# A change to a kernel

A Trainium2 kernel in raw Bass. Each change is traced through the code before it is run; then its result is given, and at the end why.

## The inputs

From the reference program:

~~~python
D_MODEL = 1024
BATCH = 1
SEQ = 512
DEPTH = 2
GRID_W = 64
EPS = 1e-6
A_HEADS = 8
A_KV_HEADS = 2
A_HEAD_DIM = 64
A_GROUP = A_HEADS // A_KV_HEADS
A_BLOCK = 128
ROPE_THETA = 10000.0
ROPE_FREQS = A_HEAD_DIM // 4
DN_HEADS = 8
DN_DK = 64
DN_DV = 64
DN_CONV_W = 5
DN_CHUNK = 64
D_FF = 2816
FFN_CONV_W = 3
N_BRANCH = 2
A_Q = A_HEADS * A_HEAD_DIM
A_KV = A_KV_HEADS * A_HEAD_DIM
DN_QK = DN_HEADS * DN_DK
DN_V = DN_HEADS * DN_DV
SPLIT_SIZES = (A_Q, A_KV, A_KV, DN_QK, DN_QK, DN_V, 2 * DN_HEADS, 2 * DN_HEADS, DN_V, N_BRANCH * D_MODEL)
N_IN = A_Q + 2 * A_KV + 2 * DN_QK + 2 * DN_V + 4 * DN_HEADS + N_BRANCH * D_MODEL
HEAD_DIM = 64
Q_BLOCK = 128
NSA_HEADS = 8
NSA_KV_GROUPS = 2
NSA_CMP_LEN = 32
NSA_CMP_STRIDE = 16
NSA_CMP_HIDDEN = 128
NSA_SEL_LEN = 64
NSA_SEL_TOPK = 16
NSA_WINDOW = 512
FORCE_SCORE = 1e9
NSA_WIDTH = NSA_HEADS * HEAD_DIM
NSA_KV_WIDTH = NSA_KV_GROUPS * HEAD_DIM
FOX_HEADS = 8
FOX_WIDTH = FOX_HEADS * HEAD_DIM
MEM_LEN = 256
MEM_HEADS = 4
def setup_inputs(seed=0):
    out = dict(first_inputs(seed))
    for name, value in second_inputs(seed + 1).items():
        if name != "x":
            out[name + "_2"] = value
    return out
def setup_inputs(seed=0):
    import zlib
    import numpy as np
    out = dict(_drawn_inputs(seed))
    spreads = {}
    factors = {'q_norm_g': 8.0,
     'k_norm_g': 8.0,
     'norm_g_2': 4.244,
     'mem_norm_g_2': 8.0,
     'nsa_q_norm_2': 8.0,
     'nsa_k_norm_2': 8.0,
     'cmp_pe_k_2': 8.0,
     'cmp_pe_v_2': 5.955,
     'fox_q_norm_2': 8.0,
     'fox_k_norm_2': 8.0,
     'mem_q_norm_2': 8.0,
     'mem_k_norm_2': 8.0}
    for name, (base, spread) in spreads.items():
        noise = np.random.default_rng([zlib.crc32(name.encode()), seed]).standard_normal(out[name].shape)
        drawn = base * np.exp(spread * noise) if base else spread * noise
        out[name] = jnp.asarray(drawn.astype(out[name].dtype))
    for name, factor in factors.items():
        out[name] = (out[name] * factor).astype(out[name].dtype)
    return out
~~~

## The kernel

This version passes the check below. Parts that the changes do not touch are left out, as marked.

~~~python
import numpy as np
import concourse.bass as bass
from concourse import mybir
from contextlib import ExitStack
import itertools
F32 = mybir.dt.float32
F32R = mybir.dt.float32r
BF16 = mybir.dt.bfloat16
ALU = mybir.AluOpType
ACT = mybir.ActivationFunctionType
X_AX = mybir.AxisListType.X
T = 512
# ... lines 13 to 33 left out
M_MT = 2
M_MTT = 8
M_ID = 14
# ... lines 37 to 41 left out
    same = (p // 64) == (n // 64)
# ... lines 43 to 52 left out
    row, c64 = p % 64, np.arange(64)[None, :]
# ... lines 54 to 84 left out
    row, col = (t // 64).astype(f32), (t % 64).astype(f32)
# ... lines 86 to 102 left out
def v8(a):
    return a.rearrange("p (b n) -> p b n", b=8)
# ... lines 105 to 109 left out
    def up(self, step, by=1):
        assert step not in self.behind, step
        self.value += by
        self.behind[step] = self.value
        return self.sem, by
# ... lines 115 to 120 left out
    def wait_ge(self, signal, value):
        if self.passed.get(id(signal), 0) < value:
            self.passed[id(signal)] = value
            self.e.wait_ge(signal.sem, value)
# ... lines 125 to 127 left out
        self.order, self.number, self.bank, self.tmp, self.marks = [], {}, {}, {}, {}
# ... lines 129 to 136 left out
class Program:
# ... lines 138 to 140 left out
    def up(self, name, *step):
        return self.k.named(name).up(step)
    def landed(self, name, *step):
        return self.k.named(name).up(step, 16)
    def at(self, name, *step):
        s = self.k.named(name)
        return s, 1 if self.k.counting else s.known[step]
# ... lines 148 to 152 left out
    def take(self, key):
        buffer, free = self.slots.pop(0)
        self.after(free)
        (self.k.bank if isinstance(self, Tensor) else self.k.tmp)[key] = buffer
        return buffer
# ... lines 158 to 160 left out
        self.k.bank[key] = buffer
# ... lines 162 to 170 left out
    def give(self, key, *free):
        buffer = (self.k.bank if isinstance(self, Tensor) else self.k.tmp)[key]
        self.slots.append((buffer, free))
    def bank(self, key):
        return self.k.bank.get(key, self.m.ps[0][:, :]) if self.k.counting else self.k.bank[key]
    def tmp(self, key):
        return self.k.tmp.get(key, self.m.tmp6[:, 0, :]) if self.k.counting else self.k.tmp[key]
# ... lines 178 to 190 left out
        self.made += 1
    def ahead(self, key, more=AHEAD):
        upto = min(self.k.number[key] + 1 + more, len(self.k.order))
# ... lines 194 to 200 stand in the diff
        beside(plugged(self.chain(l, 0), plug, (2, 3, 6, 7, 10, 11, 14, 15)), fill, 1, 1)
        for _ in fill:
            pass
        fill = gates()
        beside(plugged(units(1), plug, (4, 5, 21, 22)), fill, 5, 4)
# ... lines 206 to 211 stand in the diff
        items = [(l, "p", g, s3, j) for s3 in range(3) for j in js]
        return overlapped((self.project_begin(key, *inputs), self.project_end(key)) for key in items)
    def later(self, l, f, half):
        n = 2 * f + half
        n += 2 if n < 4 else 1 if n < 8 else 0
        return (l, "up", n // 2, n % 2)
    def raws(self, tag):
# ... lines 219 to 221 left out
        if kind == "two":
            return 2 + l, C2["norm"], lambda c: ("vec_x", ("two", 0), c) if l else ("vec_x", 1, "ffn", 2, c)
        return l, C1[kind], lambda c: ("vec_x", l, "mix", c) if kind == "ffn" else ("vec_x", 0, "ffn", 2, c)
def together(*parts, lag=0):
    live = list(parts)
    n = 0
    while live:
        for p in list(live):
            if n < lag * parts.index(p):
                continue
            if next(p, 1) == 1:
                live.remove(p)
        n += 1
def abreast(*parts):
    live = list(parts)
    while live:
        live = [p for p in live if next(p, 1) != 1]
        yield
def beside(main, fill, n, turns):
    left = 0
    for _ in main:
# ... lines 243 to 249 left out
    for _ in rest:
        pass
def plugged(steps, plug, turns):
    for n, _ in enumerate(steps):
# ... lines 254 to 256 left out
def delayed(steps, n):
    for _ in range(n):
        yield
    yield from steps
# ... lines 261 to 263 left out
        for _ in head:
# ... lines 265 to 269 left out
    for _ in steps:
        yield
        for _ in range(n - 1):
# ... lines 273 to 275 left out
    for _ in steps:
# ... lines 277 to 287 left out
class Memory:
    def __init__(self, nc, ctx):
# ... lines 290 to 296 left out
        self.half = [[sb(f"whi{i}", [128, 1024], F32R)[:, :], lower[:, i, :]] for i in range(TILES)]
        self.eps, self.one = sb("eps", [128, 1]), sb("one", [128, 1])
        self.valid = sb("valid", [128, 1])
        self.tmp6 = sb("tmp", [128, 7, T])
# ... lines 301 to 352 left out
        self.psum = ctx.enter_context(nc.psum_tensor("psum", [128, 8, 512], F32))
        self.ps = [self.psum[:, i, :] for i in range(8)]
# ... lines 355 to 359 left out
        self.slot = [[self.xb[:, 5 * n + i, :] for i in range(5)] for n in range(2)]
        self.cs = [self.tmp6[:, i, :] for i in (3, 4, 5)]
class Attn:
    def __init__(self, q, k, v, klen, causal, row, E, PT, made, base, tile, dv=64, clear=(), each=None, lag=2):
        self.q, self.k, self.v, self.klen, self.causal, self.row = q, k, v, klen, causal, row
# ... lines 365 to 367 left out
        self.units = [(i, p) for i in range(4) for p in range(self.np)]
    def o(self, bank, p, e):
        n = p if self.dv == 64 else 2 * p + e
# ... lines 371 to 376 stand in the diff
    return slice(i * 128, (i + 1) * 128)
def grid_attn(m, l):
    return Attn(lambda p, e, i: m.aq[half(e), p, tile(i)], lambda p, e, n: m.ak[half(e), 0:n],
                lambda p, e, c: m.av[:, c, half(e)], lambda i: 512, False, None, m.aE, m.aPT,
                [("vec_qk", (l, "q", 4), "out")], 0, 0, each=lambda p: ("vec_qk", (l, "q", p), "out"), clear=[("dma_spill", l)], lag=1)
def nsa_attn(m, l, b):
    return Attn(lambda p, e, i: m.bq[half(e), p, tile(i)], lambda p, e, n: m.bk[half(e), b, 0:n],
# ... lines 384 to 393 left out
class Tensor(Program):
    def mm(self, out, left, right, first, last):
        return self.e.matmul(out, left, right, start=first, stop=last, skip_group_check=True)
    def weights(self, key, src, kt, w=128):
# ... lines 398 to 404 left out
    def lin(self, key, src, kt, hi, lo, made, n=T, amid=None):
        whi, wlo = self.weights(key, src, kt)
        ps = self.take(key)
# ... lines 408 to 415 left out
    def lin_steps(self, key, src, kt, hi, lo, made, per, free=None):
        whi, wlo = self.weights(key, src, kt)
        n = self.used - 1
        ps = self.take(key)
# ... lines 420 to 447 left out
        ps = self.take((key, "T"))
# ... lines 449 to 453 left out
        ps = self.take(key)
# ... lines 455 to 462 left out
        ps = self.take((key, "T"))
# ... lines 464 to 472 left out
    def eight(self, ps, left, right, crossed=False):
        for b in range(8):
            for a in range(2):
                last = self.one(ps, left, right, a, b, crossed)
        return last
    def one(self, ps, left, right, a, b, crossed):
        pr, s = slice(64 * a, 64 * a + 64), slice(b * 64, (b + 1) * 64)
        to = slice(64 - 64 * a, 128 - 64 * a) if crossed else pr
        return self.mm(ps[to, s], left[pr, s], right[pr, s] if right is not None else self.m.cstm[pr, M_ID, :], True, True)
    def squares(self, tag, n=T):
        ps = self.take((tag, "sum"))
# ... lines 484 to 491 left out
        ps = self.take((tag, "sum"))
# ... lines 493 to 507 left out
    def qk(self, key, ones, n=T):
        self.give(key, ("act_qk", key, "sq"))
        self.sum_of(key, ones, n)
    def attention(self, tag, f):
        units, m, lag = f.units, self.m, f.lag
# ... lines 513 to 576 left out
        ps = self.take((tag, "F", i))
# ... lines 578 to 587 left out
    def layer1(self, l):
# ... lines 589 to 607 left out
        for _ in behind(first, rest, 8, LAG):
            pass
        f, A = grid_attn(m, l), ("A", l)
# ... lines 611 to 654 left out
        key = (l, "bd")
        yield from self.lin_narrow(key, self.d["wbd"][l], 8, hi, lo, ht, 32)
        self.give((key, "T"), ("vec_dn", key, "bd1"))
        for _ in range(6):
            yield
        ps = self.take((key, "cum"))
# ... lines 661 to 668 left out
        ps = self.take((key, "tot"))
# ... lines 670 to 675 left out
        l, _, g, s3, j = key
# ... lines 677 to 681 left out
        l, _, g, s3, j = key
# ... lines 683 to 704 left out
    def unit(self, l, g, jp, r):
        m, sc = self.m, self.m.sc
        X, Y, Pm, A, AT = m.slot[r]
        key, both = (l, g, jp, r), (l, g, jp)
        col = 8 * r + 4 * g + 2 * jp
        ps, pq = self.take((key, "g")), self.take((key, "gq"))
# ... lines 711 to 715 left out
        last.then_inc(*self.up("pe_unit", key, "g"))
# ... lines 717 to 719 left out
        last.then_inc(*self.up("pe_unit", key, "gq"))
# ... lines 721 to 724 left out
        if r == 0:
# ... lines 726 to 728 left out
            for t in range(2):
                for i in range(4):
                    for a in range(2):
                        for e in range(2):
# ... lines 733 to 773 stand in the diff
        self.give((key, "u"), ("act_unit", key, "u"))
        pw = [self.take((key, "w", a)) for a in range(2)]
        for i in range(4):
            for a in range(2):
                for e in range(2):
                    pr, at = slice(64 * a, 64 * a + 64), (4 * e + i) * 64
                    last = self.mm(pw[a][64 * e:64 * e + 64, i * 64:i * 64 + 64], A[pr, at:at + 64], Y[pr, at:at + 64], True, True)
        last.then_inc(*self.up("pe_unit", key, "w"))
# ... lines 782 to 790 stand in the diff
        order = [n for b, _ in self.slots for n in range(8) if b is m.ps[n]]
        pairs = sorted((n for n in range(4) if 2 * n in order and 2 * n + 1 in order), key=lambda n: max(order.index(2 * n), order.index(2 * n + 1)))
        self.k.bank[key, "pairs"] = pairs[0:3]
        for n, role in enumerate((0, 1, "o")):
            for e in range(2):
                self.claim((key, role, e), m.ps[2 * pairs[n] + e])
        for r in range(2):
            self.after([("act_unit", (l, g, 1, r), "w"), ("vec_unit", (l, g, 1, r), "w"), ("vec_unit", (l, g, 1, r), "q", 1)])
# ... lines 799 to 865 left out
    def layer2(self, l):
# ... lines 867 to 887 left out
        def silu_gate(s, c0, per=8):
# ... lines 889 to 911 left out
        two = lambda c: (L, ("fq", "fk")[c // 4], c % 4)
        values = self.lin_wide((L, "fv"), d["wfv"][l], hi, lo, ht, 4)
        for _ in behind(lambda c: self.lin(two(c), wt[l, 14 + c], 8, hi, lo, ht) if c < 8 else next(values),
                        lambda c: self.qk(two(c), K_BO) if c < 8 else None, 9):
            pass
        for _ in values:
# ... lines 918 to 920 left out
        for _ in behind(lambda c: self.lin((L, "mq", c), wt[l, 30 + c], 8, hi, lo, ht) if c < 4 else next(fill),
                        lambda c: self.qk((L, "mq", c), K_ONE) if c < 4 else None, 5):
            pass
        together(fill, self.attention(L, mem_attn(m, l)))
        for _ in merge(2, d["wbm"]):
# ... lines 926 to 933 left out
        key = (("B", l), "gf")
# ... lines 935 to 939 left out
        ps = self.take((key, "c"))
# ... lines 941 to 953 left out
        for _ in range(5):
# ... lines 955 to 1044 left out
class Scalar(Program):
    def f(self, out, src, func, **kw):
        if func == ACT.Ln:
            self.logs()
        elif func == ACT.Tanh:
            self.has_ln = False
        return self.e.activation(out, src, func, **kw)
# ... lines 1052 to 1059 left out
    def narrow(self, key, w, made=None):
# ... lines 1061 to 1127 left out
    def qk(self, key, made, gcol, dim, last, n=T, amid=None):
# ... lines 1129 to 1132 left out
    def qk_begin(self, key, made, gcol, n=T):
        ps = self.bank(key)[:, 0:n]
# ... lines 1135 to 1138 left out
    def qk_end(self, key, dim, last, n=T):
# ... lines 1140 to 1147 left out
    def turned(self, key, to, made=None):
        self.turned_begin(key, made)
        self.turned_end(key, to)
    def turned_begin(self, key, made=None):
# ... lines 1152 to 1210 left out
        for n, _ in enumerate(self.raw("in")):
# ... lines 1212 to 1217 left out
    def layer1(self, l):
# ... lines 1219 to 1226 left out
        more = [m.xb[:, n, :] for n in (5, 6, 7)]
# ... lines 1228 to 1247 left out
        for _ in behind(first, rest, 8, LAG):
# ... lines 1249 to 1286 left out
        for n, _ in enumerate(self.uppers(("ffn", l), hi)):
            self.ahead((l, "up", (n + 1) // 2, (n + 1) % 2))
        for n, (f0, nf) in enumerate(FGROUPS):
            for f in range(f0, f0 + nf):
                yg, yv, s = (m.ys[:, 3 * (f % 2) + i, :] for i in range(3))
                for half in range(2):
# ... lines 1293 to 1297 left out
                    self.f((yg, yv)[half], self.bank(key), ACT.Copy, scale=self.pcol[:, col:col + 1]).then_inc(*self.up("act_ffn", l, f, half, "y"))
# ... lines 1299 to 1305 left out
                self.f(m.ffa[:, 0, f - f0], s, ACT.Copy).then_inc(*self.up("act_ffn", l, f, "hi"))
# ... lines 1307 to 1313 left out
    def scalars(self, l):
        m, sc = self.m, self.m.sc
        key = (l, "bd")
# ... lines 1317 to 1319 left out
        both = (("lnb", "bd0", "b"), ("t", "bd1", "d"))
# ... lines 1321 to 1327 left out
        for dst, src, name in both:
            self.w.wait_ge(*self.at("act_dn", key, name, 1))
            self.f(sc[dst][:, :, :], sc[dst][:, :, :], ACT.Ln, bias=m.one[:, :]).then_inc(*self.up("act_dn", key, name, 2))
        for _ in range(6):
# ... lines 1332 to 1340 left out
    def project_begin(self, key):
        l, _, g, s3, j = key
# ... lines 1343 to 1348 left out
        self.f(y, self.bank(key), ACT.Copy, scale=self.pcol[:, col:col + 1]).then_inc(*self.up("act_proj", key, "y"))
        yield
        yield
    def project_end(self, key):
        m = self.m
        l, _, g, s3, j = key
# ... lines 1355 to 1358 left out
        if s3 == 2:
            yield
            self.w.wait_ge(*self.at("pe_proj", key, "T"))
            self.f(m.vtok[g][:, :, j * 128:(j + 1) * 128], v4(self.bank((key, "T"))), ACT.Copy).then_inc(*self.up("act_proj", key, "tok"))
# ... lines 1363 to 1377 left out
        if s3 == 1:
            self.w.wait_ge(*self.at("pe_proj", key, "T"))
            self.f(m.ktok[g][:, :, j * 128:(j + 1) * 128], v4(self.bank((key, "T"))), ACT.Copy).then_inc(*self.up("act_proj", key, "tok"))
        yield
    def unit(self, l, g, jp, r):
        m = self.m
        X, Y, Pm, A, AT = m.slot[r]
        key = (l, g, jp, r)
        yield
        self.w.wait_ge(*self.at("pe_unit", key, "gq"))
        self.f(AT, self.bank((key, "gq")), ACT.Exp).then_inc(*self.up("act_unit", key, "D"))
        yield
        self.w.wait_ge(*self.at("vec_unit", key, "a2"))
        self.f(Y, Y, ACT.Exp, scale=-1.0).then_inc(*self.up("act_unit", key, "Y"))
        yield
        self.w.wait_ge(*self.at("vec_unit", key, "a1"))
        self.f(X, X, ACT.Exp).then_inc(*self.up("act_unit", key, "X"))
# ... lines 1395 to 1406 stand in the diff
        to = m.u[:, r, :, :].rearrange("p i (j e d) -> p j e i d", j=2, e=2)[:, jp]
        self.f(to, self.bank((key, "u")).rearrange("p (e i d) -> p e i d", e=2, i=4), ACT.Copy).then_inc(*self.up("act_unit", key, "u"))
        self.w.wait_ge(*self.at("pe_unit", key, "w"))
# ... lines 1410 to 1418 stand in the diff
        o2 = self.pair(key, 2)
        for s in range(8):
            yield
            if s < 4:
                for r in range(2):
                    c = s if r == 0 else 7 - s
                    i, a = c // 2, c % 2
                    pr = slice(64 * a, 64 * a + 64)
                    self.w.wait_ge(*self.at("pe_chain", key, "o", s, r))
                    to = m.o[pr, i, 256 * g:256 * g + 256].rearrange("p (j e d) -> p e j d", j=2, e=2)
                    self.f(to, m.psum[pr, o2:o2 + 2, 0:128].rearrange("p e (j d) -> p e j d", j=2), ACT.Copy).then_inc(*self.up("act_chain", key, "o", s, r))
            yield
# ... lines 1431 to 1441 left out
    def plug(self, l):
        for name, c in PLUGGED:
# ... lines 1444 to 1449 left out
            if (name, c) == ("d", 7):
                self.w.wait_ge(*self.at("vec_attn", ("A", l), "o", 3))
# ... lines 1452 to 1464 left out
    def outputs(self, l):
# ... lines 1466 to 1471 left out
        for i in range(4):
            yield
            self.w.wait_ge(*self.at("vec_mix", l, "gated", i))
            self.f(m.odr[:, 0, :, i * 128:(i + 1) * 128], v4(self.tmp((l, "gated", i))), ACT.Copy).then_inc(*self.up("act_mix", l, "od", i))
# ... lines 1476 to 1486 left out
        more = [m.cE[:, :], m.cPT[:, :], m.cR[:, :]]
# ... lines 1488 to 1519 left out
        for _ in behind(lambda c: self.ahead((L, ("fq", "fk")[c // 4], c % 4)) if c < 8 else next(values),
                        lambda c: rest2(c) if c < 8 else None, 9):
            pass
        for _ in values:
# ... lines 1524 to 1528 left out
        for _ in behind(lambda c: self.ahead((L, "mq", c) if c < 4 else (L, "mg", 1, 0)),
                        lambda c: self.qk((L, "mq", c), self.prod((L, "mq", c)), C2["mq"], 128, "out") if c < 4 else next(fill), 5):
# ... lines 1531 to 1534 left out
        for _ in self.merge(l, 2):
# ... lines 1536 to 1547 left out
        key = (("B", l), "gf")
# ... lines 1549 to 1563 left out
        ps = self.bank((key, "c"))
# ... lines 1565 to 1686 left out
class Vector(Program):
    def tt(self, out, a, b, op):
        return self.e.tensor_tensor(out, a, b, op)
# ... lines 1690 to 1710 left out
    def scaled_in_place(self, key, tag, rows=128):
        ps = self.bank(key)[0:rows, :]
# ... lines 1713 to 1731 left out
    def qk(self, key, dst, scale, turned, n=T):
# ... lines 1733 to 1782 left out
        I, n = f.tile + i, 2 * f.np
# ... lines 1784 to 1808 left out
    def layer1(self, l):
# ... lines 1810 to 1832 left out
        for _ in behind(first, rest, 8, LAG):
            pass
        A, f = ("A", l), grid_attn(m, l)
# ... lines 1836 to 1878 left out
        for n, _ in enumerate(self.normal(("ffn", l))):
# ... lines 1880 to 1905 left out
    def scalars(self, l):
        m, sc = self.m, self.m.sc
        key = (l, "bd")
        over = lambda a: B(a[:, :, None], 2, 4)
# ... lines 1910 to 1914 left out
        self.tt(sc["bd1"][:, :, :], pv[:, 16:32], over(self.prow[:, 16:32]), ALU.add).then_inc(*self.up("vec_dn", key, "bd1"))
        yield
        self.w.wait_ge(*self.at("act_dn", key, "b", 2))
        self.stt(sc["lnb"][:, :, :], sc["bd0"][:, :, :], 0.0, sc["lnb"][:, :, :], ALU.min, ALU.subtract).then_inc(*self.up("vec_dn", key, "lnb"))
# ... lines 1919 to 1923 left out
        self.stt(sc["g"][:, :, :], sc["t"][:, :, :], -1.0, over(self.prow[:, 0:16]), ALU.mult, ALU.mult).then_inc(*self.up("vec_dn", key, "g"))
        for _ in range(5):
# ... lines 1926 to 1930 left out
        self.tt(sc["kd"][:, :, :], pg[:, 1], sc["gc"][:, :, :], ALU.subtract).then_inc(*self.up("vec_dn", key, "kd0"))
# ... lines 1932 to 1936 left out
        l, _, g, s3, j = key
# ... lines 1938 to 1941 left out
        ps, y = self.bank(key), self.tmp((key, "y"))
# ... lines 1943 to 1951 left out
        l, _, g, s3, j = key
# ... lines 1953 to 1966 left out
    def unit(self, l, g, jp, r):
        m, sc = self.m, self.m.sc
        X, Y, Pm, A, AT = m.slot[r]
        key, both = (l, g, jp, r), (l, g, jp)
        col = 8 * r + 4 * g + 2 * jp
        ident = B(m.cstm[:, M_ID, None, :], 1, 8)
# ... lines 1973 to 1977 left out
        self.w.wait_ge(*self.at("pe_unit", key, "g"))
        self.tt(v8(Pm), v8(self.bank((key, "g"))), each("gc"), ALU.subtract).then_inc(*self.up("vec_unit", key, "gd"))
        self.w.wait_ge(*self.at("vec_unit", key, "gd"))
        self.stt(v8(Y), v8(Pm), 0.0, each("lnb"), ALU.max, ALU.subtract).then_inc(*self.up("vec_unit", key, "a2"))
        self.tt(v8(X), v8(Pm), B(m.cstm[:, M_BU + r, None, :], 1, 8), ALU.min).then_inc(*self.up("vec_unit", key, "a1"))
        yield
        self.w.wait_ge(*self.at("vec_proj", (l, "p", g, 0, jp), "out"))
        self.w.wait_ge(*self.at("act_unit", key, "D"))
        self.tt(m.qd[:, r, jp, :], m.zs[g][:, 0, jp, :], AT, ALU.mult).then_inc(*self.up("vec_unit", key, "qd"))
        yield
        self.w.wait_ge(*self.at("act_unit", key, "Y"))
        self.w.wait_ge(*self.at("pe_unit", both, "kq"))
        for e in range(2):
            s = slice(256 * e, 256 * e + 256)
            self.tt(A[:, s], Y[:, s], self.bank((both, "kq", e))[:, 0:256], ALU.mult).then_inc(*self.up("vec_unit", key, "A", e))
        yield
        self.w.wait_ge(*self.at("act_unit", key, "X"))
        for e in range(2):
            s = slice(256 * e, 256 * e + 256)
# ... lines 1997 to 2005 stand in the diff
            if b == 1:
                self.w.wait_ge(*self.at("act_proj", (l, "p", g, 1, 1), "tok"))
                self.tt(e4(A), tok(m.ktok[g]), each4("bgc"), ALU.mult).then_inc(*self.up("vec_unit", key, "kb"))
# ... lines 2009 to 2015 stand in the diff
                self.tt(e4(X), tok(m.vtok[g]), each4("hb"), ALU.mult).then_inc(*self.up("vec_unit", key, "vb"))
            self.w.wait_ge(*self.at("pe_unit", key, "Y", b))
            self.tt(Y, Y, self.bank((key, "Y", b)), ALU.subtract).then_inc(*self.up("vec_unit", key, "Y", b))
            yield
        self.w.wait_ge(*self.at("pe_unit", key, "w"))
# ... lines 2021 to 2029 stand in the diff
        heads = lambda a: a.rearrange("p (j e d) -> p e j d", j=2, e=2)
        two = lambda a: a.rearrange("p (j d) -> p j d", j=2)
        each = lambda a: a.rearrange("p e (j d) -> p e j d", j=2)
        place = lambda s, r: ((s if r == 0 else 7 - s) // 2, (s if r == 0 else 7 - s) % 2)
        banks = [self.pair(key, n) for n in range(3)]
        for s in range(8):
            for r in range(2 if s > 0 else 0):
                i, a = place(s, r)
                pr = slice(64 * a, 64 * a + 64)
                us = heads(m.u[pr, r, i, :])
                self.w.wait_ge(*self.at("pe_chain", key, "w", s, r))
                self.tt(us, us, each(m.psum[pr, banks[r]:banks[r] + 2, 0:128]), ALU.subtract).then_inc(*self.up("vec_chain", key, "v", s, r))
            yield
            for r in range(2 if s < 7 else 0):
                if s == 0:
                    self.w.wait_ge(*self.at("pe_chain", key, "k", s, r))
                    self.e.tensor_copy(m.S[:, r, :, 0:64], two(m.psum[:, banks[r], 128:256])).then_inc(*self.up("vec_chain", key, "S", s, r))
                    continue
                self.w.wait_ge(*self.at("pool_chain", key, s, r))
                self.w.wait_ge(*self.at("pe_chain", key, "k", s, r))
                self.tt(m.S[:, r, :, 0:64], m.S[:, r, :, 64:128], two(m.psum[:, banks[r], 128:256]), ALU.add).then_inc(*self.up("vec_chain", key, "S", s, r))
            if s >= 4:
                for r in range(2):
                    i, a = place(s, r)
                    pr = slice(64 * a, 64 * a + 64)
                    to = heads(m.o[pr, i, 256 * g:256 * g + 256])
                    self.w.wait_ge(*self.at("act_chain", key, "o", 7 - s, 1 - r))
                    self.w.wait_ge(*self.at("pe_chain", key, "o", s, r))
                    self.tt(to, to, each(m.psum[pr, banks[2]:banks[2] + 2, 0:128]), ALU.add).then_inc(*self.up("vec_chain", key, "o", s, r))
            yield
# ... lines 2060 to 2078 left out
    def outputs(self, l):
        m = self.m
        self.w.wait_ge(*self.at("act_mix", l, "or"))
        self.e.tensor_scalar(m.rs4[:, :, :], m.rs4[:, :, :], 0.5, None, ALU.mult).then_inc(*self.up("vec_mix", l, "half"))
        self.w.wait_ge(*self.at("vec_mix", l, "half"))
        for i in range(4):
# ... lines 2085 to 2094 left out
            self.tt(m.odr[:, 1, :, sl], v4(f), m.odr[:, 0, :, sl].bitcast(F32), ALU.subtract).then_inc(*self.up("vec_mix", l, "od", i))
# ... lines 2096 to 2146 left out
        for _ in behind(lambda c: self.ahead((L, ("fq", "fk")[c // 4], c % 4) if c < 8 else ((L, "fv"), "w", 0)),
                        lambda c: rest2(c) if c < 8 else None, 9):
# ... lines 2149 to 2161 left out
        for _ in behind(lambda c: self.ahead((L, "mq", c) if c < 4 else (L, "mg", 1, 0)),
                        lambda c: self.qk((L, "mq", c), m.bq[:, c, :], 128.0 ** -0.5, None) if c < 4 else next(fill), 5):
# ... lines 2164 to 2170 left out
        for c, _ in enumerate(self.merge(l, 2)):
# ... lines 2172 to 2184 left out
        key = (("B", l), "gf")
# ... lines 2186 to 2207 left out
        for _ in range(6):
# ... lines 2209 to 2220 left out
    def hidden(self, l):
# ... lines 2222 to 2224 left out
        blocks = lambda a: a.rearrange("p (n a) -> p n a", a=16)
        self.e.memset(m.kcb[:, :, :], 0.0).then_inc(*self.up("vec_cmp", L, "kz"))
        self.e.memset(m.vc[:, :, :], 0.0).then_inc(*self.up("vec_cmp", L, "vz"))
        for which in range(2):
# ... lines 2229 to 2248 left out
            for g in range(2):
                src = slice(64 * g, 64 * g + 64)
                for half in range(2):
                    col = B(self.pcol[src, None, pe + 16 * half:pe + 16 * half + 16], 1, 31)
                    to = (K2[:, g, :] if half == g else cross)[src, 0:496]
                    self.tt(blocks(to), blocks(kk[src, 16 * half:16 * half + 496]), col, ALU.add).then_inc(*self.up("vec_cmp", key, "pe", g, half))
# ... lines 2255 to 2263 left out
    def compressed(self, l):
# ... lines 2265 to 2268 left out
        for i in range(4):
# ... lines 2270 to 2275 left out
            self.tt(v3(E), v3(ps[:, 0:256]), B(mx[:, 0:8, None], 2, 32), ALU.subtract).then_inc(*self.up("vec_cmp", L, "sub", i))
# ... lines 2277 to 2330 left out
    def finish(self, l, b):
        m = self.m
        L = ("B", l)
        for c in range(4):
# ... lines 2335 to 2339 left out
            self.tt(m.oR[:, 1, c], f, m.oR[:, 0, c].bitcast(F32), ALU.subtract).then_inc(*self.up("vec_feat", L, b, "lo", c))
            self.give((L, "fin", b, c), ("act_feat", L, b, c), ("vec_feat", L, b, "lo", c))
class Pool(Program):
    def tt(self, out, a, b, op):
        return self.e.tensor_tensor(out, a, b, op)
    def run(self):
        m = self.m
        self.slots = [(b, ()) for b in m.cs]
        self.last = None
        for l in range(2):
            self.w.wait_ge(*self.at("vec_qk", (l, "q", ORDER_Q[4]), "out"))
# ... lines 2351 to 2357 stand in the diff
                self.shares(("B", l), nsa_attn(m, l, b), lambda i, h: m.g24[:, i, 12 * (h % 2) + 3 * (h // 2) + 1 + b:12 * (h % 2) + 3 * (h // 2) + 2 + b])
            self.shares(("B", l), fox_attn(m, l))
            self.shares(("B", l), mem_attn(m, l))
    def shares(self, tag, f, gate=None):
        m = self.m
        for u, (i, p) in enumerate(f.units):
# ... lines 2364 to 2373 left out
    def unit(self, l, g, jp, r):
        m, sc = self.m, self.m.sc
        X, Y, Pm, A, AT = m.slot[r]
        key = (l, g, jp, r)
        MT, MTT = (M_MT, M_MTT) if r == 0 else (M_MTT, M_MT)
        over = lambda k: B(m.cstm[:, k, None, :], 1, 8)
        if jp == 1:
            heads = lambda a: a.rearrange("p i (h e) -> p i h e", h=4)
            hs = slice(8 * r + 4 * g, 8 * r + 4 * g + 4)
            self.w.wait_ge(*self.at("act_proj", (l, "p", g, 1, 1), "tok"))
            self.w.wait_ge(*self.at("act_dn", (l, "bd"), "kd"))
            self.tt(heads(m.kdec[:, r]), heads(m.ktok[g][:, :, :]), B(sc["kd"][:, hs, :].rearrange("p c i -> p i c")[:, :, :, None], 3, 64), ALU.mult).then_inc(*self.up("pool_unit", key, "kdec"))
            self.last = "pool_unit", key, "kdec"
        yield
        yield
        yield
        yield
# ... lines 2391 to 2412 stand in the diff
                block(b + 1)
# ... lines 2414 to 2422 stand in the diff
        self.w.wait_ge(*self.at("act_dn", (l, "bd"), "egt"))
        for s in range(1, 7):
            for r in range(2):
                c = s if r == 0 else 7 - s
                self.w.wait_ge(*self.at("vec_chain", key, "S", s - 1, r))
                self.tt(m.S[:, r, :, 64:128], m.S[:, r, :, 0:64], B(m.egt[:, c % 2, r, 2 * g:2 * g + 2, c // 2:c // 2 + 1], 2, 64), ALU.mult).then_inc(*self.up("pool_chain", key, s, r))
        self.last = "pool_chain", key, 6, 1
class Sync(Program):
# ... lines 2431 to 2455 left out
        key, n, to = turned
# ... lines 2457 to 2485 left out
    def layer2(self, l):
        m, d = self.m, self.d
        L = ("B", l)
        for c in range(8):
            self.w.wait_ge(*(self.at("vec_x", ("two", 0), c) if l else self.at("vec_x", 1, "ffn", 2, c)))
# ... lines 2491 to 2498 left out
        for which in range(2):
# ... lines 2500 to 2514 left out
            for g in range(2):
                half = 1 - g
                self.w.wait_ge(*self.at("vec_cmp", key, "pe", g, half))
                self.e.dma_start(m.bv[64 * half:64 * half + 64, 2 + g, 0:496], kk[64 * g:64 * g + 64, 0:496]).then_inc(*self.landed("dma_cross", key, g))
# ... lines 2519 to 2532 left out
        for engine in (Tensor, Scalar, Vector, Pool, Sync):
# ... lines 2534 to 2549 left out
def arrange(a):
# ... lines 2551 to 2563 left out
    two = lambda v: np.concatenate([v, v], axis=1)[:, :, None]
# ... lines 2565 to 2607 left out
~~~

## The check

Each version is built for the chip and then run in the instruction-level simulator with its race detector on. The run must end, and the outputs must be finite and agree with the reference within bounds. A version can fail by a data race, a semaphore race, a deadlock, NaN or inf, wrong values, a read of memory that it has not written, or a refusal by the build. The simulator fills memory that was never written with NaN and refuses most reads of bytes that still belong to an earlier tile.

## Change 1, to the kernel above

~~~diff
--- before.py
+++ after.py
@@ -194,7 +194,7 @@
         while self.made < upto:
             self.one_ahead()
     def mixed(self, l, attention, scalars, begun, project, gates, plug):
-        units = lambda g: abreast(self.units(l, g, 0), self.units(l, g, 1))
+        units = lambda g: itertools.chain(self.units(l, g, 0), self.units(l, g, 1))
         fill = itertools.chain(attention(), project(1, (0, 1)))
         beside(abreast(scalars, begun, delayed(project(0, (1,)), 0)), fill, 1, 1)
         beside(plugged(units(0), plug, (0, 1, 4, 5, 21, 22)), fill, 1, 1)
@@ -206,6 +206,8 @@
         beside(self.chain(l, 1), fill, 5, 4)
         for _ in fill:
             pass
+    def units(self, l, g, jp):
+        return abreast(self.unit(l, g, jp, 0), delayed(self.unit(l, g, jp, 1), 1))
     def gates_with(self, b, c):
         return () if b == 0 else (c,) if b == 1 else (0, 1) if c == 0 else (c + 1,) if c < 7 else ()
     def project(self, l, g, js, *inputs):
@@ -371,6 +373,8 @@
         return bank[64 * e:64 * e + 64, n * 128:(n + 1) * 128] if self.dv == 64 else bank[:, n * 128:(n + 1) * 128]
     def e(self, U):
         return self.E[:, U % self.E.shape[1], :]
+def away(r, n):
+    return r == 0 or n < 4
 def half(e):
     return slice(64 * e, 64 * e + 64)
 def tile(i):
@@ -733,41 +737,32 @@
                             er, cs = slice(64 * e, 64 * e + 64), slice(i * 128 + 64 * a, i * 128 + 64 * a + 64)
                             last = self.mm(kq[e][64 * a:64 * a + 64, t * 256 + i * 64:t * 256 + i * 64 + 64], m.zs[g][er, 1, jp, cs], m.zs[g][er, 1 - t, jp, cs], True, True)
             last.then_inc(*self.up("pe_unit", both, "kq"))
+        yield
+        yield
+        ps = self.take((key, "AT"))
+        self.w.wait_ge(*self.at("vec_unit", key, "A", 1))
+        if r == 0:
+            self.eight(ps, A, None, True).then_inc(*self.up("pe_unit", key, "AT"))
+            self.give((key, "AT"), ("act_unit", key, "AT", 1))
+        else:
+            pn = self.take((key, "AT", 1))
+            for n in range(4):
+                for a in range(2):
+                    self.one(ps, A, None, a, n, True)
+                    last = self.one(pn, A, None, a, n + 4, False)
+            last.then_inc(*self.up("pe_unit", key, "AT"))
+            self.give((key, "AT"), ("act_unit", key, "AT", 0))
+            self.give((key, "AT", 1), ("act_unit", key, "AT", 1))
+        yield
+        if r == 1:
             for e in range(2):
                 self.give((both, "kq", e), *[("vec_unit", (l, g, jp, s), "q", e) for s in range(2)])
         yield
-        yield
-        ps = self.take((key, "AT"))
-        self.w.wait_ge(*self.at("vec_unit", key, "A", 1))
-        self.eight(ps, A, None, True).then_inc(*self.up("pe_unit", key, "AT"))
-        self.give((key, "AT"), ("act_unit", key, "AT"))
-        yield
-        yield
-        for b in range(1, 6):
-            C = self.tmp((key, "C", b))
-            ps = self.take((key, "P", b))
-            self.w.wait_ge(*self.at("pool_unit", key, "C", b))
-            self.w.wait_ge(*self.at("vec_unit", key, "X", b - 1))
-            self.eight(ps, C, X, True).then_inc(*self.up("pe_unit", key, "P", b))
-            self.give((key, "P", b), ("act_unit", key, "P", b))
-            yield
-            self.w.wait_ge(*self.at("act_unit", key, "P", b))
-            self.w.wait_ge(*self.at("vec_unit", key, "Y", b - 1))
-            if b < 5:
-                px, py = self.take((key, "X", b)), self.take((key, "Y", b))
-                for n in range(8):
-                    for a in range(2):
-                        last = self.one(px, Y, Pm, a, n, True)
-                        if (n, a) == (7, 1):
-                            last.then_inc(*self.up("pe_unit", key, "X", b))
-                        last = self.one(py, Pm, Y, a, n, False)
-                last.then_inc(*self.up("pe_unit", key, "Y", b))
-                self.give((key, "X", b), ("vec_unit", key, "X", b))
-            else:
-                py = self.take((key, "Y", b))
-                self.eight(py, Pm, Y).then_inc(*self.up("pe_unit", key, "Y", b))
-            self.give((key, "Y", b), ("vec_unit", key, "Y", b))
-            yield
+        if r == 0:
+            yield from self.levels(l, g, jp)
+        else:
+            for _ in range(10):
+                yield
         ps = self.take((key, "u"))
         self.w.wait_ge(*self.at("vec_unit", key, "Y", 5))
         self.eight(ps, Y, X).then_inc(*self.up("pe_unit", key, "u"))
@@ -782,9 +777,73 @@
         self.give((key, "w", 0), ("act_unit", key, "w"))
         self.give((key, "w", 1), ("vec_unit", key, "w"))
         yield
-    def units(self, l, g, r):
-        for jp in range(2):
-            yield from self.unit(l, g, jp, r)
+    def levels(self, l, g, jp):
+        m = self.m
+        one, two = (l, g, jp, 0), (l, g, jp, 1)
+        X0, Y0, P0 = m.slot[0][0:3]
+        X1, Y1, P1 = m.slot[1][0:3]
+        blocks = [(n, a) for n in range(8) for a in range(2)]
+        near = [(n, a) for n, a in blocks if not away(1, n)]
+        far = [(n, a) for n, a in blocks if away(1, n)]
+        for b in range(1, 6):
+            ps, C = self.take((one, "P", b)), self.tmp((one, "C", b))
+            self.w.wait_ge(*self.at("pool_unit", one, "C", b))
+            self.w.wait_ge(*self.at("vec_unit", one, "X", 1, b - 1))
+            if b == 1:
+                self.eight(ps, C, X0, True).then_inc(*self.up("pe_unit", one, "P", b))
+            else:
+                px, pn, py = (self.take((two, *k, b - 1)) for k in (("X", 0), ("X", 1), ("Y",)))
+                self.w.wait_ge(*self.at("act_unit", two, "P", b - 1, 1))
+                self.w.wait_ge(*self.at("vec_unit", two, "Y", b - 2))
+                for k, (n, a) in enumerate(blocks):
+                    last = self.one(ps, C, X0, a, n, True)
+                    if k == 15:
+                        last.then_inc(*self.up("pe_unit", one, "P", b))
+                    if k < 8:
+                        self.one(pn, Y1, P1, near[k][1], near[k][0], False)
+                    else:
+                        self.one(py, P1, Y1, near[k - 8][1], near[k - 8][0], False)
+                for k, (n, a) in enumerate(far):
+                    last = self.one(px, Y1, P1, a, n, True)
+                    if k == 7:
+                        last.then_inc(*self.up("pe_unit", two, "X", b - 1))
+                    last = self.one(py, P1, Y1, a, n, False)
+                last.then_inc(*self.up("pe_unit", two, "Y", b - 1))
+                for e in range(2):
+                    self.give((two, "X", e, b - 1), ("vec_unit", two, "X", e, b - 1))
+                self.give((two, "Y", b - 1), ("vec_unit", two, "Y", b - 1))
+            self.give((one, "P", b), ("act_unit", one, "P", b, 1))
+            yield
+            self.w.wait_ge(*self.at("act_unit", one, "P", b, 1))
+            self.w.wait_ge(*self.at("vec_unit", one, "Y", b - 1))
+            if b < 5:
+                px, py = self.take((one, "X", b)), self.take((one, "Y", b))
+                for n, a in blocks:
+                    last = self.one(px, Y0, P0, a, n, True)
+                    if (n, a) == (7, 1):
+                        last.then_inc(*self.up("pe_unit", one, "X", b))
+                    last = self.one(py, P0, Y0, a, n, False)
+                last.then_inc(*self.up("pe_unit", one, "Y", b))
+                self.give((one, "X", b), ("vec_unit", one, "X", 1, b))
+            else:
+                py = self.take((one, "Y", b))
+                self.eight(py, P0, Y0).then_inc(*self.up("pe_unit", one, "Y", b))
+            self.give((one, "Y", b), ("vec_unit", one, "Y", b))
+            ps, pn, C = self.take((two, "P", 0, b)), self.take((two, "P", 1, b)), self.tmp((two, "C", b))
+            self.w.wait_ge(*self.at("pool_unit", two, "C", b))
+            self.w.wait_ge(*self.at("vec_unit", two, "X", 1, b - 1))
+            for k in range(8):
+                self.one(ps, C, X1, far[k][1], far[k][0], True)
+                last = self.one(pn, C, X1, near[k][1], near[k][0], False)
+            last.then_inc(*self.up("pe_unit", two, "P", b))
+            for e in range(2):
+                self.give((two, "P", e, b), ("act_unit", two, "P", b, e))
+            yield
+        py = self.take((two, "Y", 5))
+        self.w.wait_ge(*self.at("act_unit", two, "P", 5, 1))
+        self.w.wait_ge(*self.at("vec_unit", two, "Y", 4))
+        self.eight(py, P1, Y1).then_inc(*self.up("pe_unit", two, "Y", 5))
+        self.give((two, "Y", 5), ("vec_unit", two, "Y", 5))
     def chain(self, l, g):
         m = self.m
         key = (l, g)
@@ -1395,12 +1454,21 @@
         yield
         self.w.wait_ge(*self.at("pe_unit", key, "AT"))
         self.w.wait_ge(*self.at("vec_unit", key, "qd"))
-        self.f(AT, self.bank((key, "AT")), ACT.Copy).then_inc(*self.up("act_unit", key, "AT"))
+        if r == 0:
+            self.f(AT, self.bank((key, "AT")), ACT.Copy).then_inc(*self.up("act_unit", key, "AT", 1))
+        else:
+            self.f(AT[:, 0:256], self.bank((key, "AT"))[:, 0:256], ACT.Copy).then_inc(*self.up("act_unit", key, "AT", 0))
+            self.f(AT[:, 256:512], self.bank((key, "AT", 1))[:, 256:512], ACT.Copy).then_inc(*self.up("act_unit", key, "AT", 1))
         yield
         yield
         for b in range(1, 6):
             self.w.wait_ge(*self.at("pe_unit", key, "P", b))
-            self.f(Pm, self.bank((key, "P", b)), ACT.Copy).then_inc(*self.up("act_unit", key, "P", b))
+            if r == 0:
+                self.f(Pm, self.bank((key, "P", b)), ACT.Copy).then_inc(*self.up("act_unit", key, "P", b, 1))
+            else:
+                for e in range(2):
+                    s = slice(256 * e, 256 * e + 256)
+                    self.f(Pm[:, s], self.bank((key, "P", e, b))[:, s], ACT.Copy).then_inc(*self.up("act_unit", key, "P", b, e))
             yield
             yield
         self.w.wait_ge(*self.at("pe_unit", key, "u"))
@@ -1410,9 +1478,6 @@
         to = m.wT[:, r, jp, :].rearrange("p (i a n) -> p a i n", a=2, n=64)[:, 0]
         self.f(to, self.bank((key, "w", 0))[:, 0:256].rearrange("p (i n) -> p i n", i=4), ACT.Copy).then_inc(*self.up("act_unit", key, "w"))
         yield
-    def units(self, l, g, r):
-        for jp in range(2):
-            yield from self.unit(l, g, jp, r)
     def chain(self, l, g):
         m = self.m
         key = (l, g)
@@ -1997,9 +2062,9 @@
             self.tt(m.M2[:, r, jp, s], X[:, s], self.bank((both, "kq", e))[:, 256:512], ALU.mult).then_inc(*self.up("vec_unit", key, "q", e))
         yield
         self.w.wait_ge(*self.at("vec_unit", key, "q", 1))
-        self.w.wait_ge(*self.at("pool_unit", key, "X1", 1))
-        self.tt(v8(X), ident, v8(Pm), ALU.subtract).then_inc(*self.up("vec_unit", key, "X", 0))
-        self.w.wait_ge(*self.at("pool_unit", key, "Y1", 1))
+        self.w.wait_ge(*self.at("pool_unit", key, "X1", 1 + r))
+        self.tt(v8(X), ident, v8(Pm), ALU.subtract).then_inc(*self.up("vec_unit", key, "X", 1, 0))
+        self.w.wait_ge(*self.at("pool_unit", key, "Y1", 1 + r))
         self.tt(v8(Y), ident, v8(Y), ALU.subtract).then_inc(*self.up("vec_unit", key, "Y", 0))
         yield
         for b in range(1, 6):
@@ -2009,7 +2074,12 @@
             yield
             if b < 5:
                 self.w.wait_ge(*self.at("pe_unit", key, "X", b))
-                self.tt(X, X, self.bank((key, "X", b)), ALU.subtract).then_inc(*self.up("vec_unit", key, "X", b))
+                if r == 0:
+                    self.tt(X, X, self.bank((key, "X", b)), ALU.subtract).then_inc(*self.up("vec_unit", key, "X", 1, b))
+                else:
+                    for e in range(2):
+                        s = slice(256 * e, 256 * e + 256)
+                        self.tt(X[:, s], X[:, s], self.bank((key, "X", e, b))[:, s], ALU.subtract).then_inc(*self.up("vec_unit", key, "X", e, b))
             else:
                 self.w.wait_ge(*self.at("act_proj", (l, "p", g, 2, 1), "tok"))
                 self.w.wait_ge(*self.at("pe_unit", key, "P", 5))
@@ -2021,9 +2091,6 @@
         to = m.wT[:, r, jp, :].rearrange("p (i a n) -> p a i n", a=2, n=64)[:, 1]
         self.e.tensor_copy(to, self.bank((key, "w", 1))[:, 0:256].rearrange("p (i n) -> p i n", i=4)).then_inc(*self.up("vec_unit", key, "w"))
         yield
-    def units(self, l, g, r):
-        for jp in range(2):
-            yield from self.unit(l, g, jp, r)
     def chain(self, l, g):
         m = self.m
         key = (l, g)
@@ -2351,7 +2418,9 @@
             self.w.wait_ge(*self.at("dma_spill", l))
             self.w.wait_ge(*self.at("dma_csta"))
             for g in range(2):
-                together(self.units(l, g, 0), self.units(l, g, 1))
+                for jp in range(2):
+                    for _ in self.units(l, g, jp):
+                        pass
                 self.chain(l, g)
         for l in range(2):
             for b in range(2):
@@ -2391,22 +2460,30 @@
         self.w.wait_ge(*self.at("vec_unit", key, "A", 1))
         if self.last is not None:
             self.w.wait_ge(*self.at(*self.last))
+        crossing = (v8, over) if r == 0 else (lambda t: v8(t)[:, 0:4], lambda k: over(k)[:, 0:4])
         for a in range(2):
-            self.tt(v8(Pm)[half(1 - a)], v8(A)[half(a)], over(MTT)[half(a)], ALU.mult).then_inc(*self.up("pool_unit", key, "X1", a))
+            some, masks = crossing
+            self.tt(some(Pm)[half(1 - a)], some(A)[half(a)], masks(MTT)[half(a)], ALU.mult).then_inc(*self.up("pool_unit", key, "X1", a))
             self.w.wait_ge(*self.at("pool_unit", key, "X1", a))
         self.last = "pool_unit", key, "X1", 1
+        if r == 1:
+            self.tt(v8(Pm)[:, 4:8], v8(A)[:, 4:8], over(MTT)[:, 0:4], ALU.mult).then_inc(*self.up("pool_unit", key, "X1", 2))
+            self.last = "pool_unit", key, "X1", 2
         yield
         def block(b):
             C = self.take((key, "C", b))
-            self.w.wait_ge(*self.at("act_unit", key, "AT"))
+            self.w.wait_ge(*self.at("act_unit", key, "AT", 1))
             self.tt(v8(C), v8(AT), over(MT + b), ALU.mult).then_inc(*self.up("pool_unit", key, "C", b))
             self.last = "pool_unit", key, "C", b
             self.give((key, "C", b), ("pe_unit", key, "P", b))
         block(1)
         self.w.wait_ge(*self.at("pool_unit", key, "C", 1))
         for a in range(2):
-            self.tt(v8(Y)[half(a)], v8(AT)[half(1 - a)], over(MT)[half(1 - a)], ALU.mult).then_inc(*self.up("pool_unit", key, "Y1", a))
+            some, masks = crossing
+            self.tt(some(Y)[half(a)], some(AT)[half(1 - a)], masks(MT)[half(1 - a)], ALU.mult).then_inc(*self.up("pool_unit", key, "Y1", a))
             self.w.wait_ge(*self.at("pool_unit", key, "Y1", a))
+        if r == 1:
+            self.tt(v8(Y)[:, 4:8], v8(AT)[:, 4:8], over(MT)[:, 0:4], ALU.mult).then_inc(*self.up("pool_unit", key, "Y1", 2))
         yield
         for b in range(1, 6):
             if b < 5:
@@ -2414,9 +2491,6 @@
             yield
             yield
         yield
-    def units(self, l, g, r):
-        for jp in range(2):
-            yield from self.unit(l, g, jp, r)
     def chain(self, l, g):
         m = self.m
         key = (l, g)
~~~

### Trace

1. Hunks in order.
 - `mixed`: `units(g)` becomes a chain over jp of `self.units(l, g, jp)`, which runs r=0 and r=1 abreast with r=1 one step late. It previously ran the two r streams abreast.
 - `away(r, n)`: for r=1, blocks n<4 are crossed and n>=4 are not.
 - Tensor `unit`: AT for r=1 goes to two banks, the `kq` give moves to r=1, and the P/X/Y loop moves to `levels`.
 - `levels`: r=0 and r=1 matmuls are interleaved. r=1's P and X use two banks each, keyed `("P", e, b)` and `("X", e, b)`.
 - Scalar: AT and P copies are split for r=1, with new step names ending in 0 or 1.
 - Vector: waits `X1`/`Y1` at `1 + r`; the X update is split for r=1.
 - Pool: crossing products cover blocks 0:4 for r=1, plus a straight product for 4:8; the `run` loop is over jp.

2. Does the data land in the right half? Take r=1, n=0, a=0. A is in partitions 0-63 and AT is crossed to 64-127. `X1` writes Pm[half(1)] from A[half(0)], so X sits in 64-127. C comes from AT, also in 64-127. P: `self.one(ps, C, X1, far..., True)` with a=1 lands in 0-63. Y comes from AT[half(1)] into half(0). The X update `one(px, Y1, P1, a, n, True)` goes to 64-127, where X is. py is straight.
 For n=5, a=0: AT, X, C, P, Y and pn all stay in 0-63. Both layouts are consistent, as is r=0, which is unchanged.
 The masks are used on either half; C and the crossing already needed that, and `row, c64 = p % 64` is printed. `u` uses Y and vb-filled X, both straight.

3. Column halves: n<4 is columns 0:256, which is e=0, and bank `("X",0)`/`("P",0)` is the far one. Vector reads `self.bank((key, "X", e, b))[:, s]` and Scalar reads `("P", e, b)` over the same `s`. Near matmuls write n=4..7, columns 256:512, in `pn`. For AT, `n + 4` goes to `pn` and is read from 256:512. Each read column has been written on all 128 partitions, since a runs over both.

4. Row tiles in one bank: a crossed a=1 block and a straight a=0 block both write partitions 0-63 from different row tiles. The Trainium skill (PSUM page) reports collisions for that in one bank and quadrant. Here ps/px hold only crossed blocks, and pn/py only straight ones. In the mixed loop for b>=2, ps, pn, py and px are four different takes. So each quadrant of a bank sees one row tile.

5. Step names. Waits against increments:
 - `act_unit ... "AT", 1`: incremented for both r; Pool waits on it.
 - `act_unit one "P", b, 1` and `two "P", b, 1`: both incremented. Scalar is FIFO by the PSUM page, so half 1 covers half 0.
 - `vec_unit ... "X", 1, b-1`: b-1=0 comes from `"X", 1, 0`; 1..4 come from both branches.
 - Frees `vec_unit two "X", e, b-1`, b-1=1..4: all made.
 - `X1`/`Y1` at 1 for r=0 and at 2 for r=1: made.
 - `pe_unit two "P", b`, `"X", b-1`, `"Y", b-1`, and `"Y", 5` in the tail: each made once, so the `assert step not in self.behind` holds.
 Readers of old names in left-out lines cannot be seen.

6. PE step times with r=0's AT at s: r=1's AT at s+1; `levels` b=1 at s+2 and s+3; b=5 at s+10 and s+11; tail and r=0's `u` at s+12. r=1 gives kq at s+2, yields ten times over s+3..s+12, and runs `u` at s+13. So two's Y 5 is issued before two's `u`. Yields in the r=0 stream match the old count.

7. Hazards on r=1's tiles. X/Y at level b-1 read P1 and Y1; they are issued with one's P b, after `act_unit two P b-1 1` and `vec_unit two Y b-2`. At b=2 that is Y 0; at b=5, Y 3; the tail takes Y 4. P1 is overwritten by Scalar after `pe_unit two P b`, issued later on PE, and matmuls complete in order. X1 is rewritten after `pe_unit two X b-1`, issued after two's P b-1 read it. The X increment at k=7 follows all pn writes and the last px write. vb waits `pe_unit P 5`, X's last reader.
 A is overwritten by kb: for r=1 Vector has passed X1 2 (Pool read all of A) and Y1 2, which follows act AT and hence PE's AT read.

8. Does the late kq give break anything? r=0's two banks stay held over three or so steps; `q` of both r must finish before reuse. The give now comes after r=1's g, gq and AT are issued, so no PE instruction before those can wait on r=1's `q`. Vector's q for r=1 waits only act X. Scalar reaches that after r=0's AT copy, which PE has issued. No cycle.

9. Pool's three C buffers: takes run one1, one2, two1, two2, one3, two3, one4, two4, one5, two5. The fourth waits P one1, the fifth P one2, the sixth P two1, the seventh P two2, the eighth P one3, the ninth P two3, the tenth P one4. PE order is P one1, P two1, P one2, P two2, and so on. P one2 also needs Y 0 of two, which needs Pool's Y1 two, issued before any of those waits except prior-unit ones. Every wait points backwards.

10. Vector order: XY one1, XY two1, XY one2, ..., XY two4, one5, two5. PE issues them in that order. Scalar's P one b, P two b also agrees. With as few as four free banks, `levels` b>=2 takes banks freed by P two b-1 and by X, Y one b-1; the second half takes those freed by two's X, Y b-1 and P one b. All have been issued earlier. No deadlock among these.

11. Peak banks in one step is four (ps, px, pn, py), and kq is returned by then. Attention and plugged work may hold banks at the same time, and `chain` wants three whole pairs from `order`, whose history has changed. The lines that show how many banks those hold are left out. This remains the open risk, unsupported by a printed line.

12. Pool's new straight products: input and output in the same partitions, SBUF only, operands [128,4,64]. Y1 2 is not waited on by Pool, but Vector waits on it. X1 2 is put in `self.last`. Legal and ordered.

13. Forecast: layout, names, order and banks agree on the printed lines. The riskiest new access is the read of P1 by r=1's X/Y matmuls inside r=0's P loop, closed by `self.w.wait_ge(*self.at("act_unit", two, "P", b - 1, 1))`. The remaining doubt is bank supply with the fill work. A pass is expected.

Verdict before the run: it passes the check (chance of passing: 77 in 100).

### Result

The version passed the check. It also gave the right result on a Trainium2 chip.

## Why change 1 passed

A near version failed with a data race:

~~~text
PsumBankConflict: PSUM bank conflict (core 0): PE WRITE(psum) and the earlier PE WRITE(psum) both use PSUM bank 4, partitions 0-31, and nothing orders them: the earlier instruction is PE instruction #662 and engine PE is only synchronized with PE instructions through #630. PSUM collision: two Tensor Engine matmuls from different row tiles (stationary operands at SBUF partitions 64 and 0, tiling mode 64x64) write the same PSUM bank quadrant (partitions 0-63 and 0-63) without ordering. The PE array runs different row tiles of one tiling mode concurrently; on trn2 this is NRT error 1004 (PSUM_COLLISION) at 4 or more fp32 columns per matmul and silently wrong sums at 1-2 columns.
[cut]
~~~

From that version to this one (the hunks that bear on the fault; 7 others are left out):

~~~diff
--- before.py
+++ after.py
@@ -375,5 +375,5 @@
         return self.E[:, U % self.E.shape[1], :]
 def away(r, n):
-    return r == 0 or n % 2 == 0
+    return r == 0 or n < 4
 def half(e):
     return slice(64 * e, 64 * e + 64)
@@ -742,9 +742,16 @@
         ps = self.take((key, "AT"))
         self.w.wait_ge(*self.at("vec_unit", key, "A", 1))
-        for n in range(8):
-            for a in range(2):
-                last = self.one(ps, A, None, a, n, away(r, n))
-        last.then_inc(*self.up("pe_unit", key, "AT"))
-        self.give((key, "AT"), ("act_unit", key, "AT"))
+        if r == 0:
+            self.eight(ps, A, None, True).then_inc(*self.up("pe_unit", key, "AT"))
+            self.give((key, "AT"), ("act_unit", key, "AT", 1))
+        else:
+            pn = self.take((key, "AT", 1))
+            for n in range(4):
+                for a in range(2):
+                    self.one(ps, A, None, a, n, True)
+                    last = self.one(pn, A, None, a, n + 4, False)
+            last.then_inc(*self.up("pe_unit", key, "AT"))
+            self.give((key, "AT"), ("act_unit", key, "AT", 0))
+            self.give((key, "AT", 1), ("act_unit", key, "AT", 1))
         yield
         if r == 1:
@@ -782,10 +789,10 @@
             ps, C = self.take((one, "P", b)), self.tmp((one, "C", b))
             self.w.wait_ge(*self.at("pool_unit", one, "C", b))
-            self.w.wait_ge(*self.at("vec_unit", one, "X", b - 1))
+            self.w.wait_ge(*self.at("vec_unit", one, "X", 1, b - 1))
             if b == 1:
                 self.eight(ps, C, X0, True).then_inc(*self.up("pe_unit", one, "P", b))
             else:
-                px, py = self.take((two, "X", b - 1)), self.take((two, "Y", b - 1))
-                self.w.wait_ge(*self.at("act_unit", two, "P", b - 1))
+                px, pn, py = (self.take((two, *k, b - 1)) for k in (("X", 0), ("X", 1), ("Y",)))
+                self.w.wait_ge(*self.at("act_unit", two, "P", b - 1, 1))
                 self.w.wait_ge(*self.at("vec_unit", two, "Y", b - 2))
                 for k, (n, a) in enumerate(blocks):
@@ -794,5 +801,5 @@
                         last.then_inc(*self.up("pe_unit", one, "P", b))
                     if k < 8:
-                        self.one(px, Y1, P1, near[k][1], near[k][0], False)
+                        self.one(pn, Y1, P1, near[k][1], near[k][0], False)
                     else:
                         self.one(py, P1, Y1, near[k - 8][1], near[k - 8][0], False)
@@ -817,20 +825,21 @@
                     last = self.one(py, P0, Y0, a, n, False)
                 last.then_inc(*self.up("pe_unit", one, "Y", b))
-                self.give((one, "X", b), ("vec_unit", one, "X", b))
+                self.give((one, "X", b), ("vec_unit", one, "X", 1, b))
             else:
                 py = self.take((one, "Y", b))
                 self.eight(py, P0, Y0).then_inc(*self.up("pe_unit", one, "Y", b))
             self.give((one, "Y", b), ("vec_unit", one, "Y", b))
-            ps, C = self.take((two, "P", b)), self.tmp((two, "C", b))
+            ps, pn, C = self.take((two, "P", 0, b)), self.take((two, "P", 1, b)), self.tmp((two, "C", b))
             self.w.wait_ge(*self.at("pool_unit", two, "C", b))
-            self.w.wait_ge(*self.at("vec_unit", two, "X", b - 1))
+            self.w.wait_ge(*self.at("vec_unit", two, "X", 1, b - 1))
             for k in range(8):
-                for n, a in (near[k], far[k]):
-                    last = self.one(ps, C, X1, a, n, away(1, n))
+                self.one(ps, C, X1, far[k][1], far[k][0], True)
+                last = self.one(pn, C, X1, near[k][1], near[k][0], False)
             last.then_inc(*self.up("pe_unit", two, "P", b))
-            self.give((two, "P", b), ("act_unit", two, "P", b))
+            for e in range(2):
+                self.give((two, "P", e, b), ("act_unit", two, "P", b, e))
             yield
         py = self.take((two, "Y", 5))
-        self.w.wait_ge(*self.at("act_unit", two, "P", 5))
+        self.w.wait_ge(*self.at("act_unit", two, "P", 5, 1))
         self.w.wait_ge(*self.at("vec_unit", two, "Y", 4))
         self.eight(py, P1, Y1).then_inc(*self.up("pe_unit", two, "Y", 5))
~~~

The easiest place to break was row-tile mixing in one PSUM bank. For r=1, `away` makes blocks n<4 crossed and n>=4 straight. `one` sends a crossed a=1 block from stationary partitions 64-127 to output partitions 0-63, and a straight a=0 block from 0-63 to those same 0-63. Both the PSUM skill page and the message give the deciding rule: different row tiles of one tiling mode must not write one bank and quadrant unordered.

This version separates them. `pn = self.take((key, "AT", 1))`, the `("P", 0, b)`/`("P", 1, b)` takes and `px, pn, py` put crossed and straight blocks in different banks, so each bank's quadrant is fed by one row tile per group. A reused bank first waits, through `take`, for the engine that evacuated it.

The near version wrote all of r=1's AT with `self.one(ps, A, None, a, n, away(r, n))` into one bank. Block (0,1), crossed, goes from partition 64 to 0-63. Block (1,0), straight, goes from partition 0 to 0-63. That is the pair of "stationary operands at SBUF partitions 64 and 0" on "partitions 0-63 and 0-63". The message does not name the group: AT is likely, being issued first, while its P and X groups mixed tiles the same way.

The unchanged kernel sent all of AT, P and X crossed, so one tile fed each quadrant.

The trace in hindsight. Step 4 decided it: it asked exactly the row-tile question and closed it with the separate takes. One count is off. Step 8 says "three or so steps": with r=0's AT at s, the `kq` increment is at s-2 and the give at s+2, four steps. Its conclusion of no cycle is unaffected. Step 11's doubt about bank supply and the pair claims in `chain` rested on left-out lines, as did step 5's remark on old names; the pass settles both for this program. Step 13 names the P1 read as riskiest, closed by its wait, though the near failure shows the bank sharing of step 4 was the nearer danger. The recounts in steps 2, 6 and 9 (partition halves, step times, C buffer order) hold.

To carry over. When a change lets some matmul blocks cross partition halves and others stay straight, list for each PSUM bank and quadrant the stationary start partition of every unordered writer. Two different row tiles of one tiling mode there collide, even on disjoint columns.
